# A change to a kernel

A Trainium2 kernel in Tile. Each change is traced through the code before it is run; then its result is given, and at the end why.

## The inputs

From the reference program:

~~~python
D_MODEL = 1024
BATCH = 1
SEQ = 256
DEPTH = 2
HEAD_DIM = 64
N_HEADS = D_MODEL // HEAD_DIM
SB_HEADS = N_HEADS // 2
NSA_HEADS = N_HEADS - SB_HEADS
NSA_KV_GROUPS = 2
FOX_HEADS = N_HEADS
CMP_LEN = 32
CMP_STRIDE = 16
SEL_LEN = 64
SEL_TOP = 16
WINDOW = 512
N_BRANCH = 3
Q_BLOCK = 128
ROPE_THETA = 500000.0
ROT_DIM = HEAD_DIM // 4
D_FF = 256 * ((8 * D_MODEL // 3 + 255) // 256)
CONV_WIDTH = 3
NORM_EPS = 1e-6
N_EVEN = (DEPTH + 1) // 2
N_ODD = DEPTH // 2
SB_W = SB_HEADS * HEAD_DIM
NSA_QW = NSA_HEADS * HEAD_DIM
NSA_KVW = NSA_KV_GROUPS * HEAD_DIM
EVEN_SPLITS = (SB_W, SB_W, SB_W, NSA_QW) + (NSA_KVW,) * 6 + (NSA_HEADS * N_BRANCH,)
EVEN_IN = sum(EVEN_SPLITS)
FOX_W = FOX_HEADS * HEAD_DIM
ODD_SPLITS = (FOX_W, FOX_W, FOX_W, FOX_HEADS)
ODD_IN = sum(ODD_SPLITS)
N_A_LAYERS = DEPTH // 2
N_B_LAYERS = DEPTH - N_A_LAYERS
D_FF_2 = 2816
A_HEADS = 8
A_KEY_DIM = 128
A_VAL_DIM = D_MODEL // A_HEADS
A_FORGET_DIM = A_HEADS * A_KEY_DIM
A_CHUNK = 64
B_GROUPS = 3
def setup_inputs(seed=0):
    out = dict(first_inputs(seed))
    for name, value in second_inputs(seed + 1).items():
        if name != "x":
            out[name + "_2"] = value
    return out
def setup_inputs(seed=0):
    import zlib
    import numpy as np
    out = dict(_drawn_inputs(seed))
    spreads = {}
    factors = {'ev_cmp_pos_k': 8.0, 'ffn_conv_b': 3.286, 'k_gain_2': 4.075, 'b_q_gain_2': 3.897}
    for name, (base, spread) in spreads.items():
        noise = np.random.default_rng([zlib.crc32(name.encode()), seed]).standard_normal(out[name].shape)
        drawn = base * np.exp(spread * noise) if base else spread * noise
        out[name] = jnp.asarray(drawn.astype(out[name].dtype))
    for name, factor in factors.items():
        out[name] = (out[name] * factor).astype(out[name].dtype)
    return out
~~~

## The kernel

This version passes the check below. Parts that the changes do not touch are left out, as marked.

~~~python
import math
from contextlib import ExitStack
import numpy as np
import concourse.bass as bass
import concourse.tile as tile
from concourse import mybir
from concourse._compat import with_exitstack
F32 = mybir.dt.float32
F32R = mybir.dt.float32r
BF16 = mybir.dt.bfloat16
U32 = mybir.dt.uint32
AF = mybir.ActivationFunctionType
ALU = mybir.AluOpType
AX = mybir.AxisListType
P = 128
T = 256
KC = 8
# ... lines 18 to 21 left out
BIG = -1e30
# ... lines 23 to 29 left out
def _constants():
# ... lines 31 to 76 left out
    sel = np.zeros((P, 16), np.float32)
# ... lines 78 to 87 left out
    off, at = {}, 0
# ... lines 89 to 101 left out
HEAD_PAD, TAIL_PAD = 384, 288 - APART
# ... lines 103 to 153 left out
PIECE_AT = {}
# ... lines 155 to 163 left out
class Net:
    def __init__(self, ctx, tc, wall, xin, consts, params, cmpw, pe, fw, rel, out, stop):
# ... lines 166 to 176 left out
        self.sp = pool("sp", 4)
        self.bp.tile([P, HEAD_PAD // 4], F32, name="pad_head")
        self.sp.tile([P, TAIL_PAD // 4], F32, name="pad_tail", bufs=1)
# ... lines 180 to 212 left out
    def psum(self, shape=(P, 512), tag="mm"):
        t = self.ps.tile([P, 512], F32, name="ps_" + tag, tag=tag, bufs=self.tags[tag])
        n = int(np.prod(shape[1:]))
        v = t[:shape[0], :n]
        if len(shape) == 3:
            v = v.rearrange("p (a b) -> p a b", a=shape[1])
        elif len(shape) == 4:
            v = v.rearrange("p (a b c) -> p a b c", a=shape[1], b=shape[2])
        return v
# ... lines 222 to 225 left out
        at, nk, nc_ = PIECE_AT[key]
# ... lines 227 to 230 left out
    def w(self, *key):
        _, nk, nc_ = PIECE_AT[key]
        n = nk * nc_
        if key == PIECES[0][0]:
            _, H, L = self.first_w
        else:
            raw, H, L = self.w_tiles()
# ... lines 238 to 244 left out
        nc.tensor.matmul(out, A[0], B[0], start=start, stop=False)
        nc.tensor.matmul(out, A[0], B[1], start=False, stop=False)
        nc.tensor.matmul(out, A[1], B[0], start=False, stop=stop)
    def gemm_a(self, out, W, j, X=None, n=P):
        XH, XL = X or (self.xH, self.xL)
# ... lines 250 to 252 left out
    def gemm(self, out, W, by_token=False, X=None, w0=0, chunks=None, cut=False):
        nc = self.nc
        X = X or (self.xH, self.xL)
        c0, c1 = chunks or (0, KC)
        k = {"skip_group_check": True}
        for c in range(c0, c1):
            for j in range(2):
                s = slice(j * P, (j + 1) * P)
                sw = slice(w0 + j * P, w0 + (j + 1) * P)
                if by_token:
                    A, B = [z[:, c, s] for z in X], [z[:, c - c0, :] for z in W]
                else:
                    A, B = [z[:, c - c0, sw] for z in W], [z[:, c, :] for z in X]
# ... lines 266 to 275 left out
    def mm(self, out, l, r, start=True, stop=True, **k):
        self.nc.tensor.matmul(out, l, r, start=start, stop=stop, **k)
    def split_x(self, m, gain, XH=None, XL=None, par=False):
        nc = self.nc
        XH, XL = (self.xH if XH is None else XH), (self.xL if XL is None else XL)
        g = gain[:, m:m + 1]
        x, H, L = self.x[:, m, :], XH[:, m, :], XL[:, m, :]
        if par:
            x = x.rearrange("p (n t) -> p t n", t=2)
            H, L = (z.rearrange("p (t n) -> p t n", t=2) for z in (H, L))
        nc.scalar.activation(H, x, AF.Copy, scale=g)
        nc.vector.scalar_tensor_tensor(L, x, g, H.bitcast(F32), op0=ALU.mult, op1=ALU.subtract)
# ... lines 288 to 316 left out
        nc.scalar.activation(dst, v, AF.Exp, scale=-0.5)
# ... lines 318 to 325 left out
        for tt in range(2):
# ... lines 327 to 363 left out
        for tt in range(2):
# ... lines 365 to 384 left out
    def ffn(self, tag, alpha, conv, done, first=None, extra=None):
        nc, tc = self.nc, self.tc
        with ExitStack() as ctx:
# ... lines 388 to 400 left out
            def project(m, n):
                o = self.psum((P, 2, T))
                W = self.w(tag, n, m)
                self.gemm(o, W, cut=(m, n) in ((2, "g"), (10, "u") if extra else None))
                return o
            def act(m, g, u):
# ... lines 407 to 411 left out
                else:
                    a = pads[(m // 2) % 3]
                    nc.vector.tensor_mul(a[:, :, 2:], g, Rb)
                    for j in range(2):
                        w3 = [cw[:, (m + j) * 3 + i:(m + j) * 3 + i + 1] for i in range(3)]
                        nc.scalar.activation(t1[:, j, :], a[:, j, 2:], AF.Identity, scale=w3[2],
                                             bias=cb[:, m + j:m + j + 1])
                        for i in (1, 0):
                            nc.vector.scalar_tensor_tensor(t1[:, j, :], a[:, j, i:i + T], w3[i], t1[:, j, :],
                                                           op0=ALU.mult, op1=ALU.add)
# ... lines 422 to 427 left out
            R = first() if first else self.norm()
            for m in range(2, NF, 2):
# ... lines 430 to 434 left out
                if extra is not None and m == 8:
                    extra(hp, R)
            for m in range(0, KC, 2):
                o = [self.psum((P, T)) for _ in range(2)]
                for k0, nk in ((0, 8), (8, 8), (16, 6)):
                    W = self.w(tag, "o", m, k0)
                    for j in range(2):
                        for c in range(nk):
                            k = k0 + c
                            s = slice(j * P, (j + 1) * P)
                            self.mm3(o[j], (W[0][:, c, s], W[1][:, c, s]), (hH[:, k, :], hL[:, k, :]),
                                     k == 0, k == NF - 1)
                for j in range(2):
# ... lines 448 to 450 left out
                    else:
                        nc.vector.scalar_tensor_tensor(x, o[j], alpha, x, op0=ALU.mult, op1=ALU.add)
                    done(m + j)
    def wout(self, tag, oH, oL, done):
        nc = self.nc
        k1 = FIRST
        for m in range(0, KC, 2):
            W = self.w(tag, "o", m)
            o = self.psum((P, 2, T))
            self.gemm(o, W, X=(oH, oL), chunks=(0, k1), cut=m == 0)
            nc.vector.tensor_add(self.x[:, m:m + 2, :], o, self.x[:, m:m + 2, :])
        for m in range(0, KC, 2):
            if m % 4 == 0:
                W = self.w(tag, "p", m)
            o = self.psum((P, 2, T))
            self.gemm(o, W, X=(oH, oL), w0=m % 4 * P, chunks=(k1, KC))
            nc.vector.tensor_add(self.x[:, m:m + 2, :], o, self.x[:, m:m + 2, :])
            for j in range(2):
                done(m + j)
# ... lines 470 to 478 stand in the diff
    def softmax(self, Sl, masks, scale, sums, joint=False):
        nc = self.nc
        n = len(Sl)
        Pt = self.ap.tile([P, n * 384], F32, name=f"Pt{n}")
        A = lambda i: Pt[:, i * 256:(i + 1) * 256]
        B = lambda i: Pt[:, n * 256 + i * 128:n * 256 + (i + 1) * 128]
        mx = self.sp.tile([P, 2, n], F32, name=f"mx{n}")
        for i in range(n):
            nc.vector.tensor_tensor_reduce(A(i), Sl[i][:, 0:256], masks[i][:, 0:256], 1.0, 2 * BIG,
                                           ALU.add, ALU.max, mx[:, 1, i:i + 1])
            nc.vector.tensor_tensor_reduce(B(i), Sl[i][:, 256:384], masks[i][:, 128:256], 1.0, 2 * BIG,
                                           ALU.add, ALU.max, mx[:, 0, i:i + 1])
        if joint:
            nm = self.sp.tile([P, 2], F32, name="nmj")
            nc.vector.tensor_reduce(nm[:], mx[:], AX.X, ALU.max, negate=True)
            if scale != 1.0:
                nc.vector.tensor_scalar(nm[:], nm[:], scale, None, ALU.mult)
            for h, (a, b) in ((1, (0, n * 256)), (0, (n * 256, n * 384))):
                nc.scalar.activation(Pt[:, a:b], Pt[:, a:b], AF.Exp, bias=nm[:, h:h + 1], scale=scale,
                                     accum_out=sums[:, h])
        else:
            nm = self.sp.tile([P, 2, n], F32, name=f"nm{n}")
            nc.vector.tensor_scalar(nm[:], mx[:], -scale, None, ALU.mult)
            for i in range(n):
                for h, v in ((1, A(i)), (0, B(i))):
                    nc.scalar.activation(v, v, AF.Exp, bias=nm[:, h, i:i + 1], scale=scale,
                                         accum_out=sums[:, h, i:i + 1])
        return [(A(i), B(i)) for i in range(n)]
    def transpose_p(self, AB):
        nc = self.nc
        A, B = AB
        pp = self.psum((P, 384), "PT")
        for i, s in enumerate((A[:, 128:256], B, A[:, 0:128])):
            nc.tensor.transpose(pp[:, i * P:(i + 1) * P], s, self.ident[:])
        PT = self.ap.tile([P, 384], F32, name="PT", bufs=self.npt)
        nc.scalar.copy(PT[:], pp)
# ... lines 515 to 531 stand in the diff
        for tt in range(2):
            nc.tensor.transpose(p[:, tt * P:(tt + 1) * P], on[:, tt], self.ident[:])
        if rev:
            H, L = (z.rearrange("p (n t) -> p t n", t=2)[:, :, ::-1] for z in (H, L))
            p = p.rearrange("p (t n) -> p t n", t=2)
        nc.scalar.copy(H, p)
        nc.vector.tensor_sub(L, p, H.bitcast(F32))
    def even(self, done):
        nc, tc = self.nc, self.tc
        with ExitStack() as ctx:
            self.banks(ctx, mm=3, S=2, PT=2, o=1)
            cp = ctx.enter_context(tc.tile_pool(name="e_c", bufs=1))
            self.ap = ap = ctx.enter_context(tc.tile_pool(name="e_a", bufs=2))
            oH = cp.tile([P, KC, T], F32R, name="oH")
            oL = cp.tile([P, KC, T], F32R, name="oL")
            Rn = R = None
            K = {}
            def consts():
                for n in ("utri", "cmask", "cos", "sin", "rot", "cmpadd", "cmpone"):
# ... lines 551 to 564 left out
                K["esel"] = self.const("esel", cp, rows=32)
            SB = {}
# ... lines 567 to 571 left out
            def rope(dst, src, cs, sn, n):
                r = self.psum((P, n), "PT")
                self.mm(r, K["rot"][:], src)
                t = ap.tile([P, 512], F32, name="rp_t", tag="kT")
                if n == 512:
                    v = lambda z: z.rearrange("p (a b) -> p a b", a=2)
                    c2, s2 = (z[:, None, :].to_broadcast([P, 2, T]) for z in (cs, sn))
# ... lines 579 to 586 left out
            def project(*key):
                o = self.psum((P, 2, T))
                W = self.w("ev", *key)
# ... lines 590 to 616 left out
            def compress(kv):
                Y = cp.tile([P, 2, 2, T], F32, name="kx")
# ... lines 619 to 626 left out
            def compress2(Y):
# ... lines 628 to 640 left out
                for g in range(2):
                    nc.scalar.copy(kcn[64 * g:64 * g + 64, :], pk[:, 16 * g:16 * g + 15])
                kc = cp.tile([P, 15], F32, name="kcr")
                rope(kc[:], kcn[:], K["cos"][:, 31::16], K["sin"][:, 31::16], 15)
                vt = self.psum((P, 2, 64), "PT")
                for a in range(2):
                    self.mm(vt[:, a, :], K["esel"][:32, a * P:(a + 1) * P], kcs[1][:])
                vcz = cp.tile([P, P], F32, name="vcz")
                nc.scalar.copy(vcz[:], vt.rearrange("p a b -> p (a b)"))
                return kc, vcz
            def compressed(qr, kc, gview):
                Sc = [self.psum((P, 2, 4, 32), "S") for _ in range(2)]
                for j in range(4):
                    for tt in range(2):
                        for a in range(2):
                            rows = slice(64 * a, 64 * a + 64)
                            self.mm(Sc[a][:, tt, j, 0:15], qr[j // 2][rows, j % 2, tt * P:(tt + 1) * P], kc[rows, :])
# ... lines 658 to 661 left out
                bc = lambda z, tt: z[:, tt, None, :].to_broadcast([P, 8, 15])
                cm = cp.tile([P, 16], F32, name="cm")
                cja = ce[:].rearrange("p t (j a) c -> p t j a c", a=2)
                for tt in range(2):
                    for a in range(2):
                        nc.vector.scalar_tensor_tensor(cja[:, tt, :, a], Sc[a][:, tt, :, 0:15], 0.125,
                                                       bc(cv(K["cmpadd"]), tt)[:, 0:4], op0=ALU.mult, op1=ALU.add)
                cef = ce[:].rearrange("p t h c -> p (t h) c")
                nc.vector.tensor_reduce(cm[:], cef, AX.X, ALU.max)
                nc.vector.tensor_sub(cef, cef, cm[:, :, None].to_broadcast([P, 16, 15]))
                nc.scalar.activation(cef, cef, AF.Exp)
                for tt in range(2):
                    nc.vector.tensor_mul(ce[:, tt], ce[:, tt], bc(cv(K["cmpone"]), tt))
                nc.vector.tensor_reduce(cm[:], cef, AX.X, ALU.add)
                nc.vector.tensor_scalar(cm[:], cm[:], 1e-30, None, ALU.max)
                cr = cp.tile([P, 2, 4, 2], F32, name="cr")
                nc.vector.reciprocal(cr[:], cm[:].rearrange("p (t j a) -> p t j a", t=2, j=4))
                nc.vector.tensor_mul(cr[:], cr[:], gview[:, :, :, 0].rearrange("p t (a j) -> p t j a", a=2))
                for tt in range(2):
                    nc.vector.tensor_mul(Pc[:, tt, :, 0:15], ce[:, tt],
                                         cr[:, tt].rearrange("p j a -> p (j a)")[:, :, None].to_broadcast([P, 8, 15]))
                PcT = cp.tile([P, 2, T], F32, name="PcT")
                pc = self.psum((P, 2, T), "PT")
# ... lines 685 to 688 left out
                nc.scalar.copy(PcT[:], pc)
                return PcT
            NS, NO = {}, {}
            def weigh(j, b):
                rows = [slice(64 * a, 64 * a + 64) for a in range(2)]
                Sl = self.scores([qr[j // 2][r, j % 2, :] for r in rows], [kkr[r, b, :] for r in rows])
                sm = self.sp.tile([P, 2, 2], F32, name="sm2")
                ABs = self.softmax(Sl, [K["cmask"], K["cmask"]], 0.125, sm)
# ... lines 697 to 724 stand in the diff
                nc.vector.scalar_tensor_tensor(qT[:], SB.pop(("q", u)) if u == 0 else project("sq", u), 0.125, Rb,
                                               op0=ALU.mult, op1=ALU.mult)
                SB["q", u] = qT
            def sb_k(u):
                kT = ap.tile([P, 2, T], F32, name="kT")
                Rb = R[:, None, :].to_broadcast([P, 2, T])
                nc.vector.tensor_mul(kT[:], SB.pop(("k", u)) if u == 0 else project("sk", u), Rb)
                SB["k", u] = kT
            def sb_v(u):
                vN = ap.tile([P, 2, T], F32, name="vN")
                natural(SB.pop(("v", u)) if u == 0 else project("sv", u), vN)
                SB["v", u] = vN
            def first():
                for n in "qkv":
                    SB[n, 0] = project("s" + n, 0)
# ... lines 740 to 743 left out
            def stick_a(u, j, a):
                smb, idb = K["smb"], K["idb"]
                qT, kT = SB["q", u], SB["k", u]
                rows = slice(64 * a, 64 * a + 64)
                Z = self.psum((P, 512), "S")
                self.mm(Z[:, 128:384], idb[:], smb[:], stop=False, skip_group_check=True)
                self.mm(Z[:, 256:384], kT[rows, j, 0:128], qT[rows, j, 0:128], start=False, stop=True,
                        skip_group_check=True)
                self.mm(Z[:, 384:512], kT[rows, j, 0:128], qT[rows, j, 128:256], start=False, skip_group_check=True)
                self.mm(Z[:, 128:256], kT[rows, j, 128:256], qT[rows, j, 128:256], start=False, stop=True,
                        skip_group_check=True)
                Zv = Z[:, 128:512]
                sp = ap.tile([P, 384], F32, name="sb_sp", tag="PT", bufs=4)
                t = ap.tile([P, 384], F32, name="sb_t", tag="Pt2")
                nc.scalar.activation(t[:], Zv, AF.Abs)
                nc.scalar.activation(t[:], t[:], AF.Exp, scale=-1.0)
                nc.scalar.activation(t[:], t[:], AF.Ln, bias=1.0)
                nc.vector.scalar_tensor_tensor(sp[:], Zv, 0.0, t[:], op0=ALU.max, op1=ALU.add)
# ... lines 762 to 786 stand in the diff
                n, w = it[0], [int(z) for z in it[1:]]
                if n == "i":
                    first()
                elif n in "qkv":
                    (sb_q, sb_k, sb_v)["qkv".index(n)](*w)
                elif n == "a":
                    stick_a(*w)
                elif n == "b":
                    stick_b(*w)
                elif n == "G":
# ... lines 797 to 799 left out
                elif n == "D":
                    kc, vcz = compress2(E["Y"])
                elif n == "K":
                    kkr = roped(project("ks"), "kkr")
                elif n == "V":
                    vs = cp.tile([P, 2, T], F32, name="vs")
                    natural(project("vs"), vs)
                elif n == "Q":
                    qr[w[0]] = roped(project("nq", w[0]), f"nqr{w[0]}")
                elif n == "P":
                    PcT = compressed(qr, kc, gview)
                elif n == "x":
                    weigh(*w)
                elif n == "y":
                    mix(*w)
            self.wout("ev", oH, oL, done)
    def fox(self, done):
        nc, tc = self.nc, self.tc
        with ExitStack() as ctx:
            self.banks(ctx, mm=3, S=2, PT=2, o=1)
            cp = ctx.enter_context(tc.tile_pool(name="x_c", bufs=1))
            self.ap = ap = ctx.enter_context(tc.tile_pool(name="x_a", bufs=2))
            oH = cp.tile([P, KC, T], F32R, name="oH")
            oL = cp.tile([P, KC, T], F32R, name="oL")
            cmask = self.const("cmask", cp)
            self_ = self.const("sel", cp)
            sel = cp.tile([P, 16], F32R, name="selr")
            nc.scalar.copy(sel[:], self_[:])
# ... lines 828 to 834 left out
            CF = cp.tile([P, T], F32R, name="CF")
            def project(n, u):
                o = self.psum((P, 2, T))
                W = self.w("fx", n, u)
                self.gemm(o, W, n == "v")
                return o
            def forget(f, R):
# ... lines 842 to 845 left out
                nc.vector.tensor_scalar(fs[:], fs[:], self.p("bf"), None, ALU.add)
                nc.scalar.activation(ft[:], fs[:], AF.Abs)
                nc.scalar.activation(ft[:], ft[:], AF.Exp, scale=-1.0)
                nc.scalar.activation(ft[:], ft[:], AF.Ln, bias=1.0)
                nc.vector.tensor_scalar(fs[:], fs[:], 0.0, None, ALU.min)
                nc.vector.tensor_sub(ft[:], ft[:], fs[:])
                nc.vector.tensor_tensor_scan(cum[:], self.ones[:].to_broadcast([P, T]), ft[:], 0.0, ALU.mult, ALU.add)
                nc.scalar.copy(CF[:], cum[:])
                for i in (32, 96):
                    nc.vector.tensor_sub(CF[i:i + 32, :], cum[i:i + 32, :], CF[i:i + 32, :].bitcast(F32))
            def weigh(u, j, qT, kT, e):
                rows = [slice(64 * a, 64 * a + 64) for a in range(2)]
                def extra(a, S, n):
                    h = 4 * u + 2 * j + a
# ... lines 860 to 874 stand in the diff
                nc.vector.tensor_mul(qT[:], q, Rb)
            def key(u, k):
                B["k", u] = kT = ap.tile([P, 2, T], F32, name="kT")
                nc.vector.tensor_mul(kT[:], k, Rb)
            for it in FXD.split():
                n, w = it[0], [int(z) for z in it[1:]]
                if n == "a":
                    q, k = project("q", 0), project("k", 0)
                    f = self.psum((P, T), "S")
                    self.gemm_a(f, (fH[:], fL[:]), 0)
                    R = self.norm(150)
                    B["pv"] = project("v", 0)
                    Rn = self.by_token(R)
                    Rb = R[:, None, :].to_broadcast([P, 2, T])
# ... lines 889 to 895 left out
                elif n == "v":
                    B["v", w[0]] = vN = ap.tile([P, 2, T], F32, name="vN")
                    v = project("v", w[0]) if w[0] else B["pv"]
                    for tt in range(2):
                        nc.scalar.activation(vN[:, tt, :], v[:, tt, :], AF.Copy, scale=Rn[:, tt:tt + 1])
                elif n == "w":
                    B["e", w[0], w[1]] = e = []
                    weigh(*w, B["q", w[0]], B["k", w[0]], e)
                else:
                    mix(*w, B["v", w[0]], B.pop(("e", w[0], w[1])))
            self.wout("fx", oH, oL, done)
    def hgrn(self, done):
        nc, tc = self.nc, self.tc
        with ExitStack() as ctx:
            self.banks(ctx, mm=4, S=2, PT=1, o=1)
            cp = ctx.enter_context(tc.tile_pool(name="r_c", bufs=1))
            self.ap = ap = ctx.enter_context(tc.tile_pool(name="r_a", bufs=2))
            oH = cp.tile([P, KC, T], F32R, name="oH")
            oL = cp.tile([P, KC, T], F32R, name="oL")
# ... lines 915 to 919 left out
            for i in range(4):
                s = cp.tile([P, 3, P], F32, name=f"ST{i}")
                nc.gpsimd.memset(s[:], 0.0)
                STs.append(s)
# ... lines 924 to 937 left out
            def project(n, u):
                o = self.psum((P, 2, T))
                W = self.w("hg", n, u)
# ... lines 941 to 977 left out
            def out(u, a, ST, vN, m4, onat):
# ... lines 979 to 983 left out
                on = ap.tile([P, 2, P], F32, name="on", bufs=2)
                nc.scalar.copy(on[:], o)
                for tt in range(2):
                    sq = ap.tile([P, P], F32, name="osq", bufs=1)
                    nc.scalar.activation(sq[:], on[:, tt, :], AF.Square,
                                         accum_out=m4[:, 2 * a + tt:2 * a + tt + 1])
                onat.append(on)
            def gate(u, m4, onat, hg):
                rr = self.sp.tile([P, 4], F32, name="hr")
# ... lines 993 to 1000 left out
                of = ap.tile([P, 2, T], F32, name="of", bufs=1)
# ... lines 1002 to 1005 left out
            B = {}
# ... lines 1007 to 1016 left out
            def forget(u, pf):
# ... lines 1018 to 1030 left out
                X = ap.tile([P, 8, 2 * T], F32, name="X")
                x4 = lambda z: z.rearrange("p (b i) -> p b i", i=4)
                cm = x4(cf)[:, :, 1]
                G = ap.tile([P, 6, 2 * T // 4], F32, name="G", bufs=1)
# ... lines 1035 to 1046 left out
            def query(u, pq):
                X = B["X", u]
# ... lines 1049 to 1052 left out
            for it in HGD.split():
# ... lines 1054 to 1076 left out
                elif n == "o":
                    if w[1] == 0:
                        B["m", u], B["on", u] = self.sp.tile([P, 4], F32, name="hm"), []
# ... lines 1080 to 1083 left out
    def dilated(self, kH, kL, Rkv, done):
        nc, tc = self.nc, self.tc
        with ExitStack() as ctx:
# ... lines 1087 to 1089 left out
            gp = ctx.enter_context(tc.tile_pool(name="d_g", bufs=3))
            oH = cp.tile([P, KC, T], F32R, name="oH")
            oL = cp.tile([P, KC, T], F32R, name="oL")
            RM = cp.tile([P, 2, 2], F32, name="RM")
            RS = cp.tile([P, 2, 2], F32, name="RS")
            def project(u, g, n, cut):
                o = self.psum((P, 2, T))
                W = self.w("dl", n, u, g)
                self.gemm(o, W, True, None if n == "q" else (kH, kL), cut=cut)
                return o
            def scales():
                Rn = self.norm(80, tokens=True)
                for i, r in enumerate((Rn, Rkv)):
                    nc.vector.tensor_mul(RM[:, i], r[:], r[:])
                    nc.vector.tensor_scalar(RS[:, i], r[:], 0.125 if i == 0 else 1.0, None, ALU.mult)
                nc.vector.tensor_scalar(RM[:], RM[:], 1.0 / 64, None, ALU.mult)
            def head_norm(q, k):
                ss = self.sp.tile([P, 2, 2, 4], F32, name="ss")
                rs = self.sp.tile([P, 2, 2, 4], F32, name="rsh")
                raw = []
                for i, o in enumerate((q, k)):
                    r = ap.tile([P, 2, T], F32, name=f"qk{i}")
                    nc.scalar.copy(r[:], o)
                    raw.append(r)
                    sq = ap.tile([P, 2, T], F32, name="sqh", bufs=1)
                    nc.scalar.activation(sq[:], r[:], AF.Square)
                    nc.vector.tensor_reduce(ss[:, i].rearrange("p a b -> p (a b)"),
                                            sq[:].rearrange("p t (h d) -> p (t h) d", d=64), AX.X, ALU.add)
                ssf = ss[:].rearrange("p i t h -> p (i t) h")
                rsf = rs[:].rearrange("p i t h -> p (i t) h")
                nc.vector.tensor_mul(ssf, ssf, RM[:].rearrange("p i t -> p (i t)")[:, :, None].to_broadcast([P, 4, 4]))
                nc.vector.tensor_scalar(ssf, ssf, EPS, None, ALU.add)
                self.rsqrt_tiny(rsf, ssf, (4, 4))
                nc.vector.tensor_mul(rsf, rsf, RS[:].rearrange("p i t -> p (i t)")[:, :, None].to_broadcast([P, 4, 4]))
                for i, r in enumerate(raw):
                    v = r[:].rearrange("p t (h d) -> p (t h) d", d=64)
                    nc.vector.tensor_mul(v, v, rs[:, i].rearrange("p t h -> p (t h)")[:, :, None].to_broadcast([P, 8, 64]))
                return raw
            def turn(raw, g):
                out = []
                for i, (r, gn) in enumerate(zip(raw, ("qg", "kg"))):
                    dst = gp.tile([P, 2, T], F32, name="qkT"[i::2], bufs=3)
                    tp = self.psum((P, 2, 2, P), "PT")
# ... lines 1133 to 1138 left out
                    out.append(dst)
                return out
            def values(v):
                vN = gp.tile([P, 2, T], F32, name="vN", bufs=3)
                for tt in range(2):
                    nc.scalar.activation(vN[:, tt, :], v[:, tt, :], AF.Copy, scale=Rkv[:, tt:tt + 1])
                return vN
            def biases(u):
                b0 = gp.tile([P, 4, 258], F32, name="bt0", bufs=1)
                b1 = gp.tile([P, 4, 2, P], F32, name="bt1", bufs=1)
                src = lambda o, ap_: bass.AP(tensor=self.scr.tensor, offset=self.scr.offset + 4 * u * 512 + o, ap=ap_)
                for i in range(2):
# ... lines 1151 to 1161 stand in the diff
                mx = self.sp.tile([P, 2, 2], F32, name="mx")
                for a in range(2):
                    b0, b1 = bias[0][:, 2 * j + a, :], bias[1][:, 2 * j + a]
                    m0 = two(b0[:, 1:257])[:, ::-1] if t == 0 else two(b0[:, 0:258])[:, :, 0:P]
                    for i, m in enumerate((m0, b1)):
                        c = slice(256 * i, 256 * i + 256)
                        nc.vector.tensor_tensor_reduce(two(Pt[:, a, c]), two(S[a][:, c]), m, 1.0, 2 * BIG, ALU.add,
# ... lines 1169 to 1188 stand in the diff
                n, w = it[0], tuple(int(z) for z in it[1:])
                cut = heads and its[min(i + 1, len(its) - 1)][0] in "qkvns"
                heads = n in "wmt" or heads and n in "ns"
                if n == "q" or n == "k":
                    B[(n,) + w] = project(*w, n, cut)
                    if it[2:] == "0" and n == "k":
                        B["b", w[0]] = biases(w[0])
                elif n == "v":
                    B[("v",) + w] = values(project(*w, n, cut))
                elif n == "s":
                    scales()
                elif n == "n":
                    B[("r",) + w] = head_norm(B.pop(("q",) + w), B.pop(("k",) + w))
                elif n == "t":
# ... lines 1203 to 1219 stand in the diff
        dp = self.ctx.enter_context(tc.tile_pool(name="scr", bufs=1, space=bass.MemoryType.DRAM))
        scr = dp.tile([2, 16, 512], F32, name="scr")
        self.scr = scr[:]
        hot = self.const("hot", cp, rows=33)
        rel = cp.tile([33, 48], F32, name="rel")
        nc.vector.memset(rel[:], 1.0)
        nc.scalar.dma_start(rel[:32, :], self.rel)
        for i in range(2):
            pb = self.psum((16, 512), self.small)
            for c, w, g in (((0, 512, 0),), ((0, 256, 1), (256, 256, 2)))[i]:
                self.mm(pb[:, c:c + w], rel[:, 16 * g:16 * g + 16], hot[:33, 512 * i + c:512 * i + c + w])
# ... lines 1231 to 1235 left out
    def run(self):
# ... lines 1237 to 1240 left out
        self.first_w = raw, H, L = self.w_tiles()
        n, src = 2048, self.w_src(PIECES[0][0])
        NQ, nk = 4, 2
        for i in range(NQ):
            s = slice(i * n // NQ, (i + 1) * n // NQ)
            nc.sync.dma_start(self.x[:, nk * i:nk * i + nk, :], xv[:, nk * i:nk * i + nk, :])
            nc.sync.dma_start(raw[:, s], src[:, s])
        for i in range(NQ):
            s = slice(i * n // NQ, (i + 1) * n // NQ)
            for m in range(nk * i, nk * i + nk):
                self.split_x(m, self.p("an0"))
            self.w_split(raw, H, L, s)
# ... lines 1253 to 1264 left out
        def first():
# ... lines 1266 to 1271 left out
            t = self.sp.tile([P, T], F32, name="r12", bufs=1)
# ... lines 1273 to 1316 left out
def _lay(i):
# ... lines 1318 to 1326 left out
    rows = np.concatenate([np.arange(512)] + [512 + h * 64 + np.arange(64) for j in range(4) for h in (j, j + 4)])
    mats["ev_w_out"] = mats["ev_w_out"][rows]
    wall = np.empty(W_SIZE, f)
    for name, src, k0, nk, cols in PIECES:
        at, _, w = PIECE_AT[name]
# ... lines 1332 to 1372 left out
def build(arrays, stop=None):
# ... lines 1374 to 1376 left out
    for name, a in arrays.items():
        args.append(nc.dram_tensor(f"in_{name}_dram", a.shape, mybir.dt.from_np(a.dtype), kind="ExternalInput").ap())
    args.append(nc.dram_tensor("out_0_dram", (P, KC, T), F32, kind="ExternalOutput").ap())
# ... lines 1380 to 1389 left out
~~~

## The check

Each version is built for the chip and then run in the instruction-level simulator with its race detector on. The run must end, and the outputs must be finite and agree with the reference within bounds. A version can fail by a data race, a semaphore race, a deadlock, NaN or inf, wrong values, a read of memory that it has not written, or a refusal by the build. The simulator fills memory that was never written with NaN and refuses most reads of bytes that still belong to an earlier tile. Tile gives a tile its slot at its first write; tiles of one tag take their slots in the order in which the code first writes them, while other ready work may be reordered; a deadlock over slots is found when the kernel is built. The race detector takes semaphore waits and drains, with what follows from them, as order. Queue order serves between TensorE's matmuls and transposes, except in the row-tile case below; on another engine it does not order a compute instruction's write after an earlier compute instruction's read, whatever the distance. It also counts as data races, when nothing orders them, two engines on one PSUM bank and 32-partition quadrant, reads included; two matmuls from different row tiles of one tiling mode into one bank and quadrant; and two Pool instructions in which different Q7 cores both read or both write the same 16 partitions, the cores being counted from each operand's start partition. A wait on an engine's compute instruction covers its earlier compute instructions. Most reads of SBUF or PSUM bytes last written under another tensor's name are refused, padding included.

## Change 1, to the kernel above

~~~diff
--- before.py
+++ after.py
@@ -470,9 +470,9 @@
     def scores(self, q, k, extra=None):
         S = [self.psum((P, 384), "S") for _ in range(2)]
         for c, n, t in ((0, 256, slice(128, 256)), (256, 128, slice(0, 128))):
-            for a in range(2):
+            for a in (1, 0):
                 self.mm(S[a][:, c:c + n], q[a][:, t], k[a][:, 0:n], stop=extra is None)
-            for a in range(2):
+            for a in (1, 0):
                 if extra is not None:
                     extra(a, S[a][:, c:c + n], n)
         return S
@@ -515,17 +515,21 @@
         return PT
     def pv(self, o, v0, v1, PT, first):
         k = {"skip_group_check": True}
-        self.mm(o[:, 1], PT[:, 256:384], v0, start=first, stop=False, **k)
-        self.mm(o[:, 1], PT[:, 0:128], v1, start=False, **k)
-        self.mm(o[:, 0], PT[:, 128:256], v0, start=False, **k)
-    def scale_out(self, o, sm, H, L, rev=False):
-        nc = self.nc
-        rs = self.sp.tile([P, 2, 2], F32, name="rs2")
-        nc.vector.reciprocal(rs[:], sm[:])
-        on = self.ap.tile([P, 2, P], F32, name="on")
-        v = lambda z: z.rearrange("p t (a d) -> p (t a) d", d=64)
-        nc.vector.tensor_mul(v(on[:]), v(o), rs[:].rearrange("p t a -> p (t a)")[:, :, None].to_broadcast([P, 4, 64]))
-        self.heads_out(on, H, L, rev)
+        for v, t, c in ((v0, slice(0, 256), slice(128, 384)), (v1, slice(128, 256), slice(0, 128))):
+            for a in range(2):
+                self.mm(o[64 * a:64 * a + 64, t], v[a], PT[a][:, c], start=first and v is v0, stop=False, **k)
+    def scaled(self, ABs, rs):
+        for a, AB in enumerate(ABs):
+            for tt in range(2):
+                v = AB[1 - tt]
+                self.nc.vector.tensor_scalar(v, v, rs[:, tt, a:a + 1], None, ALU.mult)
+    def pair_out(self, p, H, L, rev=False):
+        nc = self.nc
+        if rev:
+            H, L = (z.rearrange("p (n t) -> p t n", t=2)[:, :, ::-1] for z in (H, L))
+            p = p.rearrange("p (t n) -> p t n", t=2)
+        nc.scalar.copy(H, p)
+        nc.vector.tensor_sub(L, p, H.bitcast(F32))
     def heads_out(self, on, H, L, rev=False):
         nc = self.nc
         p = self.psum((P, T), "PT")
@@ -697,28 +701,20 @@
                 rs = self.sp.tile([P, 2, 2], F32, name="rs2")
                 nc.vector.reciprocal(rs[:], sm[:])
                 nc.vector.tensor_mul(rs[:], rs[:], gview[:, :, j::4, 1 + b])
-                for a in range(2):
-                    for tt in range(2):
-                        v = ABs[a][1 - tt]
-                        nc.vector.tensor_scalar(v, v, rs[:, tt, a:a + 1], None, ALU.mult)
+                self.scaled(ABs, rs)
                 NS[j, b] = ABs
             def mix(j, b):
                 if b == 0:
-                    NO[0] = self.psum((P, 2, P), "o")
+                    NO[0] = self.psum((P, T), "o")
                 o, ABs = NO[0], NS.pop((j, b))
-                for a in range(2):
-                    PT = self.transpose_p(ABs[a])
-                    s = slice(128 * b + 64 * a, 128 * b + 64 * a + 64)
-                    self.pv(o[:, :, 64 * a:64 * a + 64], vs[:, 0, s], vs[:, 1, s], PT, a + b == 0)
+                PT = [self.transpose_p(AB) for AB in ABs]
+                v0, v1 = ([vs[:, i, 128 * b + 64 * a:128 * b + 64 * a + 64] for a in range(2)] for i in range(2))
+                self.pv(o, v0, v1, PT, b == 0)
                 if b == 0:
                     return
                 rr = slice(64 * (j % 2), 64 * (j % 2) + 64)
-                for tt in range(2):
-                    self.mm(o[:, tt], PcT[rr, j // 2, tt * P:(tt + 1) * P], vcz[rr, :], start=False,
-                            skip_group_check=True)
-                on = ap.tile([P, 2, P], F32, name="on")
-                nc.scalar.copy(on[:], o)
-                self.heads_out(on, oH[:, 4 + j, :], oL[:, 4 + j, :])
+                self.mm(o, vcz[rr, :], PcT[rr, j // 2, :], start=False, skip_group_check=True)
+                self.pair_out(o, oH[:, 4 + j, :], oL[:, 4 + j, :])
             def sb_q(u):
                 qT = ap.tile([P, 2, T], F32, name="qT")
                 Rb = R[:, None, :].to_broadcast([P, 2, T])
@@ -762,25 +758,21 @@
                 SB["z", u, j, a] = Z, sp
             def stick_b(u, j, a):
                 utri, nones = K["utri"], K["nones"]
-                if a == 0:
-                    NO[0] = self.psum((P, 2, P), "o")
-                o = NO[0]
                 Z, sp = SB.pop(("z", u, j, a))
                 Zv = Z[:, 128:512]
                 vN = SB["v", u]
                 self.mm(Z[:, 256:512], utri[:], sp[:, 128:384], start=False, stop=True, skip_group_check=True)
                 self.mm(Z[:, 384:512], nones[:], sp[:, 0:128], start=False, stop=True, skip_group_check=True)
                 self.mm(Z[:, 128:256], utri[:], sp[:, 0:128], start=False, stop=True, skip_group_check=True)
-                aT = ap.tile([P, 384], F32, name="PT", bufs=4)
+                aT = SB["p", a] = ap.tile([P, 384], F32, name="PT", bufs=4)
                 nc.scalar.activation(aT[:], Zv, AF.Exp)
-                h = slice((2 * j + a) * 64, (2 * j + a) * 64 + 64)
-                self.pv(o[:, :, 64 * a:64 * a + 64], vN[:, 0, h], vN[:, 1, h], aT, a == 0)
                 if a == 0:
                     return
+                o = self.psum((P, T), "o")
+                h = [slice((2 * j + i) * 64, (2 * j + i) * 64 + 64) for i in range(2)]
+                self.pv(o, *([vN[:, t, x] for x in h] for t in range(2)), [SB["p", i] for i in range(2)], True)
                 c = 2 * u + j
-                on = ap.tile([P, 2, P], F32, name="on")
-                nc.scalar.copy(on[:], o)
-                self.heads_out(on, oH[:, c, :], oL[:, c, :])
+                self.pair_out(o, oH[:, c, :], oL[:, c, :])
             E = {}
             qr = [None, None]
             for it in EVD.split():
@@ -860,15 +852,16 @@
                     self.mm(S, sel[rows[a], h:h + 1].to_broadcast([64, P]), CF[rows[a], 0:n], start=False)
                 Sl = self.scores([qT[r, j, :] for r in rows], [kT[r, j, :] for r in rows], extra)
                 sm = self.sp.tile([P, 2, 2], F32, name="sm2")
-                e[:] = [self.softmax(Sl, [cmask, cmask], 0.125, sm), sm]
+                e[:] = self.softmax(Sl, [cmask, cmask], 0.125, sm)
+                rs = self.sp.tile([P, 2, 2], F32, name="rs2")
+                nc.vector.reciprocal(rs[:], sm[:])
+                self.scaled(e, rs)
             def mix(u, j, vN, e):
-                ABs, sm = e
-                o = self.psum((P, 2, P), "o")
-                for a in range(2):
-                    PT = self.transpose_p(ABs[a])
-                    s = slice((2 * j + a) * 64, (2 * j + a) * 64 + 64)
-                    self.pv(o[:, :, 64 * a:64 * a + 64], vN[:, 0, s], vN[:, 1, s], PT, a == 0)
-                self.scale_out(o, sm, oH[:, 2 * u + j, :], oL[:, 2 * u + j, :])
+                o = self.psum((P, T), "o")
+                PT = [self.transpose_p(AB) for AB in e]
+                s = [slice((2 * j + a) * 64, (2 * j + a) * 64 + 64) for a in range(2)]
+                self.pv(o, *([vN[:, t, x] for x in s] for t in range(2)), PT, True)
+                self.pair_out(o, oH[:, 2 * u + j, :], oL[:, 2 * u + j, :])
             B = {}
             def query(u, q):
                 B["q", u] = qT = ap.tile([P, 2, T], F32, name="qT")
@@ -1151,11 +1144,11 @@
                     nc.scalar.dma_start(b0[:, :, 129 * i:129 * i + 129], src(256 * (1 - i), [[1, P], [512, 4], [1, 129]]))
                 nc.scalar.dma_start(b1[:].rearrange("p h g n -> p (h g) n"), src(16 * 512, [[1, P], [256, 8], [1, P]]))
                 return b0, b1
-            def weigh(u, G, bias, j, t, sm):
+            def weigh(u, G, bias, j, t):
                 two = lambda z: z.rearrange("p (b n) -> p b n", b=2)
                 S = [self.psum((P, 512), "S") for _ in range(2)]
                 for g, c, n in ((0, 0, 256), (1, 256, P), (2, 384, P)):
-                    for a in range(2):
+                    for a in (1, 0):
                         q, k = (G[g][i][64 * a:64 * a + 64, j, :] for i in range(2))
                         self.mm(S[a][:, c:c + n], q[:, t * P:t * P + P], k if g == 0 else k[:, t * P:t * P + P])
                 Pt = ap.tile([P, 2, 512], F32, name="Pt")
@@ -1169,20 +1162,26 @@
                                                        ALU.max, mx[:, a, i:i + 1])
                 nm = self.sp.tile([P, 2], F32, name="nmj")
                 nc.vector.tensor_reduce(nm[:], mx[:], AX.X, ALU.max, negate=True)
+                sm, rs = (self.sp.tile([P, 2], F32, name=n) for n in ("smj", "rsj"))
                 for a in range(2):
-                    nc.scalar.activation(Pt[:, a], Pt[:, a], AF.Exp, bias=nm[:, a:a + 1], accum_out=sm[:, t, a:a + 1])
+                    nc.scalar.activation(Pt[:, a], Pt[:, a], AF.Exp, bias=nm[:, a:a + 1], accum_out=sm[:, a:a + 1])
+                nc.vector.reciprocal(rs[:], sm[:])
+                for a in range(2):
+                    nc.vector.tensor_scalar(Pt[:, a], Pt[:, a], rs[:, a:a + 1], None, ALU.mult)
                 return Pt
             def mix(v, Pt, j, t, o):
+                PTs = []
                 for a in range(2):
-                    s = slice((2 * j + a) * 64, (2 * j + a) * 64 + 64)
                     pp = self.psum((P, 4, P), "PT")
                     for i in range(4):
                         nc.tensor.transpose(pp[:, i], Pt[:, a, i * P:(i + 1) * P], self.ident[:])
                     PT = ap.tile([P, 4, P], F32, name="PT", bufs=3)
                     nc.scalar.copy(PT[:], pp)
-                    for i, val in enumerate((v[0][:, 0, s], v[0][:, 1, s], v[1][:, t, s], v[2][:, t, s])):
-                        self.mm(o[:, t, 64 * a:64 * a + 64], PT[:, i], val, start=a + t + i == 0, stop=False,
-                                skip_group_check=True)
+                    PTs.append(PT)
+                for i, val in enumerate((v[0][:, 0], v[0][:, 1], v[1][:, t], v[2][:, t])):
+                    for a in range(2):
+                        self.mm(o[64 * a:64 * a + 64, t * P:t * P + P], val[:, (2 * j + a) * 64:(2 * j + a) * 64 + 64],
+                                PTs[a][:, i], start=t + i == 0, stop=False, skip_group_check=True)
             B = {}
             its, heads = DLD.split(), True
             for i, it in enumerate(its):
@@ -1203,17 +1202,15 @@
                     B[("T",) + w] = turn(B.pop(("r",) + w), w[1])
                 elif n == "w":
                     u, jj, t = w
-                    if t == 0:
-                        B["m", u, jj] = self.sp.tile([P, 2, 2], F32, name="sm2")
                     G = [B["T", u, g] for g in range(3)]
-                    B[("p",) + w] = weigh(u, G, B["b", u], jj, t, B["m", u, jj])
+                    B[("p",) + w] = weigh(u, G, B["b", u], jj, t)
                 else:
                     u, jj, t = w
                     if t == 0:
-                        o = self.psum((P, 2, P), "o")
+                        o = self.psum((P, T), "o")
                     mix([B["v", u, g] for g in range(3)], B.pop(("p",) + w), jj, t, o)
                     if t == 1:
-                        self.scale_out(o, B["m", u, jj], oH[:, 2 * u + jj, :], oL[:, 2 * u + jj, :], rev=True)
+                        self.pair_out(o, oH[:, 2 * u + jj, :], oL[:, 2 * u + jj, :], rev=True)
             self.wout("dl", oH, oL, done)
     def bias_scratch(self, cp, R=None):
         nc, tc = self.nc, self.tc
~~~

### Trace

1. The hunks, in order.
- `scores`: head order becomes `(1, 0)`; two "S" banks.
- `pv`: `o` becomes [128, 256], the partitions being head a × 64 features and the columns tokens; values are stationary and `PT[a]` moves. New `scaled` and `pair_out`; `scale_out` is removed.
- `even` weigh/mix: two "PT" tiles are live together, and the compressed branch becomes one matmul with the operands swapped.
- `stick_b`: the "o" tile and `pv` move to a == 1; `aT` is kept in `SB["p", a]` (tag "PT", bufs=4).
- `fox`: normalisation moves into `weigh` ("rs2"); two PT tiles.
- `dilated`: order `(1, 0)`, per-t "smj"/"rsj", scaling of `Pt`, two PT tiles (bufs=3), transposed `o`.

2. `scores` order. `S[0]` is allocated before `S[1]`, but `S[1]` is now written first. The slot is given at the first write, so with S=2 each still takes its own bank. Head 1 uses rows 64:128 and head 0 uses rows 0:64, so the two row tiles write different banks, extras included. `softmax` reads `Sl[i]` by index, so the values are unchanged. The next pair needs both slots released by VectorE reads, which depend on earlier matmuls. Likely no cycle forms.

3. `pv` indices. `transpose_p` lays out columns 0:128 = (A[:,128:256])ᵀ, keys 128..255 × queries tt=1; 128:256 = Bᵀ, keys 0..127 × queries tt=0; 256:384 = keys 0..127 × queries tt=1.
- First trip: v0, t=0:256, c=128:384 gives tokens tt0 then tt1 against keys 0..127.
- Second trip: v1, t=128:256, c=0:128 gives tt1 against keys 128..255.
- Shapes: lhsT [128, 64], rhs [128, 256], out [64, 256] fp32, inside one bank. This is the old sum, transposed.
- `v is v0` tests list identity; v0 and v1 are distinct lists in all three callers, including the generator unpacked in `even` mix. The stick layout (`Zv = Z[:, 128:512]`) has keys 1 × q1, keys 0 × q0, keys 0 × q1: the same order.

4. Written-bits. Does the second `start=True` erase the first head's partial sum? The Trainium skill, PSUM — Partial Sum Buffer, states that `first_mm` clears bits over the bank only on the quadrants that the matmul writes.
- Head 0 writes partitions 0:64 (quadrants 0, 1) and head 1 writes 64:128 (quadrants 2, 3). Each has its own start, since `first and v is v0` holds for both a.
- Each start matmul covers columns 0:256 and sets those bits; v1 then adds on 128:256. For b == 1, `first` is false and all four add.
- `dilated` mix: t=0, i=0 starts for both a and writes columns 0:128; i=1..3 add. At t=1, `t + i == 0` is false, the bits of 128:256 are clear from the t=0 start, so i=0 overwrites and i=1..3 add.
All of `o` is written before it is read.

5. Row tiles in the "o" bank. The `pv` matmuls all have K=128, so they differ only in column tile and write disjoint quadrants. The compressed matmul `self.mm(o, vcz[rr, :], PcT[rr, j // 2, :], start=False, ...)` has K=64, M=128: both operands start at partition 64·(j%2), out is [128, 256]. Its tiling mode (64 rows × 128 columns) differs from that of `pv` (128 × 64), and the rule counts only row tiles of one mode. For j and j+1 the row tiles differ in the same mode and bank, but `o` has bufs=1: the next tile's first write waits for the release by `pair_out`, whose ScalarE copy waited on this matmul. That is a semaphore chain. Value: old out[token, col] = PcTᵀ·vcz; new out[col, token] = vczᵀ·PcT, over both tt at once. It is the transpose.

6. `pair_out`. `nc.scalar.copy(H, p)` and `nc.vector.tensor_sub(L, p, H.bitcast(F32))` both read the "o" bank. The subtraction reads H, so it waits for the copy; the two engines are never on the bank together. Only one tensor input is in PSUM. With `rev`, p is viewed as (t n), and the columns of `o` are `t * P:t * P + P`, the layout that `heads_out` produced by transposing `on[:, tt]`.

7. Slots of tag "PT" in SBUF.
- `dilated`: bufs=3, two live, consumed by the matmuls that follow. The "PT" PSUM count there is left out; each `pp` is released by its own copy before the next is needed, so one bank suffices.
- `even`: bufs=4 by the printed `sp` and `aT` lines. Per pair: sp0, sp1, aT0, aT1. `aT0` formerly ended at its own `pv`; now it lives until b(1). At the write of `aT1`, sp0 and sp1 have had their last reads by the `utri`/`nones` matmuls issued before it, so aT0 and aT1 are live. An a-step or an `even` mix between b(0) and b(1) adds at most one `sp` each (bounded by two "S" banks) or two PT. Example: a0, a1, b0, a0', b1 has aT0, sp1, sp0' live, then sp1 frees before aT1: peak 3 to 4. A mix between b(0) and b(1) was excluded before the change, because `NO[0]` and the single "o" bank were shared.
- `fox`: two PT live needs `self.npt` ≥ 2. The value of `self.npt` and the schedule strings are left out.

8. Lifetime of "o". In `stick_b` the tile is now allocated, written and read within a == 1, a shorter life than before. `SB["p", 0]` holds the tile of the latest b(0); the old code carried `NO[0]` from a == 0 to a == 1, which required the same pairing of b(0) and b(1).

9. Normalisation.
- `scaled`: `AB[1 - tt]` with `rs[:, tt, a]`; `sums[:, h, i]` has h=1 for A and h=0 for B, so tt=1 scales A and tt=0 scales B. This is per query partition, before the transposes.
- `fox`: `sm` is written in all four entries by `accum_out` before `reciprocal`; `e[:]` is now the list of two pairs, as mix expects.
- `dilated`: `sm[:, a:a + 1]` is written for both a, then `rs`; `Pt[:, a]` is scaled over all 512 columns. Both tiles carry explicit names. The pointer scalar and the input both start at partition 0.
- Sums are at least 1 where the row maximum is subtracted, so the reciprocal is finite. The reads are tile dependencies, for which Tile emits waits, same engine included.

10. Space. New: "smj" and "rsj" in `sp`, 4 small slots each. Removed: the "on" tile in three blocks (1 KiB × 2). Growth is small. The removed `heads_out` transposes carried only waits on `on` and on their own PSUM tile.

11. Weighing. Indices, written-bits, bank sharing and scaling all close on printed lines. The riskiest new access is the pair of `start=True` matmuls into one "o" bank, closed by `o[64 * a:64 * a + 64, t]`, which puts them on disjoint quadrants. What remains possible is a slot deadlock on "PT" through the unseen `self.npt` or schedule order, and after it a row-tile conflict on the K=64 matmul. Neither follows from a printed line. The version is expected to pass.

Verdict before the run: it passes the check (chance of passing: 80 in 100).

### Result

The version passed the check.

## Why change 1 passed

A near version failed with a data race:

~~~text
PsumBankConflict: PSUM bank conflict (core 0): PE WRITE(ps_S_1106) and the earlier PE WRITE(ps_S_1106) both use PSUM bank 5, partitions 0-31, and nothing orders them: the earlier instruction is PE instruction #650 and engine PE is only synchronized with PE instructions through #637. PSUM collision: two Tensor Engine matmuls from different row tiles (stationary operands at SBUF partitions 0 and 64, tiling mode 64x128) write the same PSUM bank quadrant (partitions 0-127 and 0-127) without ordering. The PE array runs different row tiles of one tiling mode concurrently; on trn2 this is NRT error 1004 (PSUM_COLLISION) at 4 or more fp32 columns per matmul and silently wrong sums at 1-2 columns.
[cut]
~~~

From that version to this one (the hunks that bear on the fault; 2 others are left out):

~~~diff
--- before.py
+++ after.py
@@ -469,15 +469,12 @@
                 done(m + j)
     def scores(self, q, k, extra=None):
-        S = []
-        for n, t in ((256, slice(128, 256)), (128, slice(0, 128))):
-            o = self.psum((P, 2, n), "S")
-            for a in range(2):
-                self.mm(o[:, a], q[a][:, t], k[a][:, 0:n], start=a == 0, stop=extra is None and a == 1,
-                        skip_group_check=True)
-            for a in range(2):
+        S = [self.psum((P, 384), "S") for _ in range(2)]
+        for c, n, t in ((0, 256, slice(128, 256)), (256, 128, slice(0, 128))):
+            for a in (1, 0):
+                self.mm(S[a][:, c:c + n], q[a][:, t], k[a][:, 0:n], stop=extra is None)
+            for a in (1, 0):
                 if extra is not None:
-                    extra(a, o[:, a], n)
-            S.append(o)
-        return [(S[0][:, a], S[1][:, a]) for a in range(2)]
+                    extra(a, S[a][:, c:c + n], n)
+        return S
     def softmax(self, Sl, masks, scale, sums, joint=False):
         nc = self.nc
@@ -1151,18 +1147,18 @@
             def weigh(u, G, bias, j, t):
                 two = lambda z: z.rearrange("p (b n) -> p b n", b=2)
-                S = [self.psum((P, 2, 256), "S") for _ in range(2)]
-                for g, i, c in ((0, 0, slice(0, 256)), (1, 1, slice(0, P)), (2, 1, slice(P, 256))):
-                    for a in range(2):
-                        q, k = (G[g][z][64 * a:64 * a + 64, j, :] for z in range(2))
-                        self.mm(S[i][:, a, c], q[:, t * P:t * P + P], k if g == 0 else k[:, t * P:t * P + P],
-                                start=g < 2 and a == 0, stop=g != 1 and a == 1, skip_group_check=True)
+                S = [self.psum((P, 512), "S") for _ in range(2)]
+                for g, c, n in ((0, 0, 256), (1, 256, P), (2, 384, P)):
+                    for a in (1, 0):
+                        q, k = (G[g][i][64 * a:64 * a + 64, j, :] for i in range(2))
+                        self.mm(S[a][:, c:c + n], q[:, t * P:t * P + P], k if g == 0 else k[:, t * P:t * P + P])
                 Pt = ap.tile([P, 2, 512], F32, name="Pt")
                 mx = self.sp.tile([P, 2, 2], F32, name="mx")
-                m0 = [two(b[:, 1:257])[:, ::-1] if t == 0 else two(b[:, 0:258])[:, :, 0:P]
-                      for b in (bias[0][:, 2 * j + a, :] for a in range(2))]
-                for i, m in enumerate((m0, [bias[1][:, 2 * j + a] for a in range(2)])):
-                    for a in range(2):
-                        nc.vector.tensor_tensor_reduce(two(Pt[:, a, 256 * i:256 * i + 256]), two(S[i][:, a]), m[a], 1.0,
-                                                       2 * BIG, ALU.add, ALU.max, mx[:, a, i:i + 1])
+                for a in range(2):
+                    b0, b1 = bias[0][:, 2 * j + a, :], bias[1][:, 2 * j + a]
+                    m0 = two(b0[:, 1:257])[:, ::-1] if t == 0 else two(b0[:, 0:258])[:, :, 0:P]
+                    for i, m in enumerate((m0, b1)):
+                        c = slice(256 * i, 256 * i + 256)
+                        nc.vector.tensor_tensor_reduce(two(Pt[:, a, c]), two(S[a][:, c]), m, 1.0, 2 * BIG, ALU.add,
+                                                       ALU.max, mx[:, a, i:i + 1])
                 nm = self.sp.tile([P, 2], F32, name="nmj")
                 nc.vector.tensor_reduce(nm[:], mx[:], AX.X, ALU.max, negate=True)
~~~

The change could most easily have broken in the score matmuls whose order it flips to `for a in (1, 0)`. Their stationary operands start at partitions 0 and 64 with K=64, so they are different row tiles of one tiling mode, each writing all 128 partitions. The check and the Trainium skill, PSUM — Partial Sum Buffer, give the rule: two such writes into one bank and quadrant collide, and queue order does not separate them.

`S = [self.psum((P, 384), "S") for _ in range(2)]`, indexed as `S[a]`, keeps this right: each head has its own tile and bank, in either order. The `weigh` of `dilated` does the same with `(P, 512)`. These lines also stand in the kernel before the change.

The near version used `o = self.psum((P, 2, n), "S")` and wrote `o[:, a]`: both heads in one bank, 2 × 256 = 512 fp32. The message reports two PE writes to `ps_S_1106` in bank 5, stationary operands at partitions 0 and 64, mode 64x128. The pair is likely the two head matmuls of `scores`; `S[i][:, a, c]` has the same form. Message and skill page agree.

The new `pv` shares one bank safely: K=128, and `o[64 * a:64 * a + 64, t]` gives disjoint quadrants. A chip run: not run.

The trace in hindsight. Step 2 decided it, putting the two row tiles in different "S" banks; step 4 closed the written-bits of "o" by quadrant. Step 11 ranked the `start=True` pair as riskiest, while the near run failed on the "S" sharing that step 2 closed. Step 2 took S=2 from `even` and `fox`; the count in `dilated` is left out. Steps 7 and 8 rested on the unseen `self.npt` and schedule strings. The pass settles, for the build and the simulator, the "PT" slot deadlock and the row-tile conflict on the K=64 matmul with `vcz[rr, :]`.

To carry over. When K=64 matmuls for two heads are reordered or their PSUM outputs are repacked, check the start partition of each stationary operand: heads at partitions 0 and 64 that write the same quadrants need separate PSUM banks, a wait or an explicit drain. K=128 matmuls may share a bank on disjoint quadrants, each with its own start.
